# A change to a kernel

A Trainium2 kernel in raw Bass. Each change is traced through the code before it is run; then its result is given, and at the end why.

## The inputs

From the reference program:

~~~python
D_MODEL = 1024
BATCH = 1
SEQ = 512
DEPTH = 1
DEC_BATCH = 8
DEC_SEQ = 8
PAST_LEN = 512
PAGE_SIZE = 128
NSA_HEADS = 8
NSA_KV_HEADS = 2
NSA_GROUP = NSA_HEADS // NSA_KV_HEADS
HEAD_DIM = 64
CMP_LEN = 32
CMP_STRIDE = 16
CMP_HIDDEN = 4 * HEAD_DIM
SEL_BLOCK = 64
SEL_TOP = 16
WINDOW = 512
WIN_Q_BLOCK = 128
SEL_Q_BLOCK = 64
DN_HEADS = 8
DN_HEAD_DIM = 64
CONV_W = 4
DN_CHUNK = 64
NUM_BUCKETS = 32
MAX_DISTANCE = 128
N_GROUPS = 4
EXPERTS_PER_GROUP = 8
N_EXPERTS = N_GROUPS * EXPERTS_PER_GROUP
TOP_K_IN_GROUP = 2
D_EXPERT = D_MODEL // 4
EPS = 1e-6
NEG_INF = -1e30
F32 = jnp.float32
NSA_Q_DIM = NSA_HEADS * HEAD_DIM
NSA_KV_DIM = NSA_KV_HEADS * HEAD_DIM
DN_DIM = DN_HEADS * DN_HEAD_DIM
DN_CONV_DIM = 3 * DN_DIM
MIX_WIDTH = NSA_Q_DIM + DN_DIM
IN_SPLITS = (NSA_Q_DIM, NSA_KV_DIM, NSA_KV_DIM, NSA_KV_DIM, NSA_KV_DIM, NSA_KV_DIM, NSA_KV_DIM,
             3 * NSA_HEADS, DN_CONV_DIM, DN_HEADS, DN_HEADS, DN_DIM)
IN_DIM = sum(IN_SPLITS)
~~~

The reference program's inputs, by name, type and shape:

~~~text
x_prompt: float32 [1, 512, 1024]
x_sample: float32 [8, 8, 1024]
cache_cmp_k: float32 [1, 40, 128, 2, 64]
cache_cmp_v: float32 [1, 40, 128, 2, 64]
cache_sel_k: float32 [1, 40, 128, 2, 64]
cache_sel_v: float32 [1, 40, 128, 2, 64]
cache_win_k: float32 [1, 8, 512, 2, 64]
cache_win_v: float32 [1, 8, 512, 2, 64]
state_delta: float32 [1, 8, 8, 64, 64]
state_conv: float32 [1, 8, 3, 1536]
page_table: int32 [8, 4]
c_prompt: float32 [1, 1024]
c_sample: float32 [8, 1024]
rel_bias: float32 [32, 8]
w_ada: float32 [1, 1024, 6144]
b_ada: float32 [1, 6144]
norm_mix_g: float32 [1, 1024]
norm_ffn_g: float32 [1, 1024]
w_in: float32 [1, 1024, 3368]
cmp_pos_k: float32 [1, 32, 64]
cmp_w1_k: float32 [1, 2048, 256]
cmp_w2_k: float32 [1, 256, 64]
cmp_pos_v: float32 [1, 32, 64]
cmp_w1_v: float32 [1, 2048, 256]
cmp_w2_v: float32 [1, 256, 64]
conv_w: float32 [1, 4, 1536]
dn_a_log: float32 [1, 8]
dn_dt_bias: float32 [1, 8]
dn_norm_g: float32 [1, 64]
w_out: float32 [1, 1024, 1024]
router_group_w: float32 [1, 1024, 4]
router_group_b: float32 [1, 4]
router_expert_w: float32 [1, 1024, 32]
router_expert_b: float32 [1, 32]
expert_w_gate: float32 [1, 32, 1024, 256]
expert_w_up: float32 [1, 32, 1024, 256]
expert_w_down: float32 [1, 32, 256, 1024]
final_norm_g: float32 [1024]
~~~

## The kernel

This version passes the check below. Parts that the changes do not touch are left out, as marked.

~~~python
from contextlib import ExitStack
import math
import numpy as np
import concourse.bass as bass
from concourse import mybir
F32 = mybir.dt.float32
I32 = mybir.dt.int32
ALU = mybir.AluOpType
ACT = mybir.ActivationFunctionType
AX = mybir.AxisListType.X
P = 128
D = 1024
KD = D // P
SEQ = 512
NB = 8
TS = 8
NTOK = SEQ + NB * TS
TILES = 5
PT = SEQ // P
# ... lines 20 to 24 left out
H = 8
KV = 2
G = H // KV
# ... lines 28 to 30 left out
NCMP = (SEQ - CMP_LEN) // CMP_STRIDE + 1
assert NCMP == (LS - CMP_LEN) // CMP_STRIDE + 1
CMP_HIDDEN = 256
BUCKETS = 32
# ... lines 35 to 51 left out
NSEQ = NB + 1
RB_C = 519
RB_W = 1040
STRIP = 896
VAR = [0] * PT + [1]
ROWS = [P] * PT + [NB * TS]
def bucket_edges():
    half = BUCKETS // 2
    edges, last = [], -1
    for n in range(RB_C + 1):
# ... lines 62 to 70 left out
        self.eng, self.sem, self.n = eng, sem, 0
# ... lines 72 to 83 left out
def stage_front(nc, m, sb, sem, t, outs):
# ... lines 85 to 105 left out
    for g in range(len(groups)):
        slot_dmas[g % 3].append(KD * KV if g == QG else 1)
    units = []
    for g, (c, w, chan) in enumerate(groups):
        for i in range(4 if chan else TILES):
            units.append((g, i))
    last_unit = [max(n for n, u in enumerate(units) if u[0] == g) + 1 for g in range(len(groups))]
    own = ["v" if n % 2 else "a" for n in range(len(units))]
    before = lambda n, e: sum(o == e for o in own[:n + 1])
    LAST_A = max(n for n, u in enumerate(units) if u[0] != QG and own[n] == "a")
# ... lines 116 to 121 left out
    strip = lambda j: slice(32 * j, 32 * j + NSEQ)
    with ExitStack() as ctx:
# ... lines 124 to 137 left out
        rbT = tb("rbT", [H, BUCKETS])
# ... lines 139 to 147 left out
        rrow = mix[0:H, D:D + 2 * RB_W].rearrange("p (v w) -> p v w", v=2)
        rowsB = mix[:, D + 2 * RB_W:2 * D + 2 * RB_W].rearrange("p (q n) -> p q n", q=2)
# ... lines 150 to 156 left out
        def evacuate(eng, n, copy, done):
            g, i = units[n]
            c, w, chan = groups[g]
            b = bank_of(n)
            if chan:
                if g == QG:
                    copy(m.qT[:, i, :].rearrange("p (b n) -> p b n", b=2), PS[:, b:b + 2, 0:HALF]).then_inc(done, 1)
                else:
                    ch = (g - 3) * 4 + i
                    copy(m.xc[:, ch, CW - 1:CW - 1 + HALF], PS[:, b, 0:HALF])
                    copy(m.xc[:, ch, CW - 1 + HALF:CW - 1 + SEQ], PS[:, b + 1, 0:SEQ - HALF])
                    copy(m.xc[:, ch, CW - 1 + SEQ:].rearrange("p (b j) -> p b j", j=TS + CW - 1)[:, :, CW - 1:],
                         PS[:, b + 1, SEQ - HALF:HALF].rearrange("p (b j) -> p b j", j=TS)).then_inc(done, 1)
# ... lines 170 to 182 left out
        def _(sp):
# ... lines 184 to 193 left out
            def weights(g):
# ... lines 195 to 197 left out
                if g == QG:
                    for k in range(KD):
                        for v in range(KV):
                            sp.dma_start(wring[:, g % 3, k, 0:512].rearrange("p (g v d) -> p g v d", v=KV, g=G)[:, :, v],
                                         wv[:, k, v * G * HD:(v + 1) * G * HD].rearrange("p (g d) -> p g d", g=G)).then_inc(w_in[g % 3], 16)
# ... lines 203 to 221 left out
            for j in range(4):
                sp.dma_start(rowsB[strip(j)], t["b_ada"][0, WA:].rearrange("(q j n) -> j q n", j=4, n=512)[j].partition_broadcast(NSEQ)).then_inc(bb_in, 16)
            for j in range(2):
                sp.dma_start(gain2[strip(j), :], t["norm_ffn_g"][0, j * 512:(j + 1) * 512].partition_broadcast(NSEQ)).then_inc(bb_in, 16)
# ... lines 226 to 241 left out
            for j in range(4):
                sp.dma_start(m.mod_dram.ap()[:, WA:].rearrange("s (q j n) -> j s q n", j=4, n=512)[j], rowsB[strip(j)]).then_inc(b_out, 16)
# ... lines 244 to 246 left out
        def _(pool):
# ... lines 248 to 260 left out
            for i, c in enumerate((HD, TS)):
# ... lines 262 to 295 left out
            pool.dma_start(m.rb_rep.ap()[0:P, :], rows[0].partition_broadcast(P)).then_inc(rb_out, 16)
            pool.dma_start(m.rb_rep.ap()[P:P + TS, :], rows[1].partition_broadcast(TS)).then_inc(rb_out, 16)
# ... lines 298 to 302 left out
        def _(act):
# ... lines 304 to 327 left out
            for c in range(2):
                act.wait_ge(a_ps, (c + 1) * KD)
                for j in range(2, 4):
                    nc.scalar.copy(rowsA[c][:, j * 256:(j + 1) * 256], PS[strip(j), 5, c * 256:(c + 1) * 256]).then_inc(row_a, 1)
                act.wait_ge(modT_ok, 2 * c + 2)
                act.wait_ge(hx_v, TILES)
                for k in range(c * KC, (c + 1) * KC, 2):
                    nc.scalar.activation(hT[:, k, 0:SEQ], hT[:, k, 0:SEQ], ACT.Identity, scale=modT[:, 1, k, 0:1], bias=modT[:, 0, k, 0:1]).then_inc(hT_a, 1)
            act.wait_ge(dch, 1)
            for n, (g, i) in enumerate(units):
# ... lines 338 to 345 left out
        def _(dve):
# ... lines 347 to 368 left out
            def prompt(k):
                V.tensor_scalar(hT[:, k, 0:SEQ], hT[:, k, 0:SEQ], modT[:, 1, k, 0:1], modT[:, 0, k, 0:1], ALU.mult, ALU.add).then_inc(hT_v, 1)
            for c in range(2):
                ks = slice(c * KC, (c + 1) * KC)
                dve.wait_ge(a_ps, (c + 1) * KD)
                for j in range(2):
                    V.tensor_copy(rowsA[c][:, j * 256:(j + 1) * 256], PS[strip(j), 5, c * 256:(c + 1) * 256]).then_inc(row_v, 1)
# ... lines 376 to 386 left out
                by_b = hT[:, ks, SEQ:].rearrange("p k (b j) -> p k b j", j=TS)
# ... lines 388 to 394 left out
            def bias_rows():
                dve.wait_ge(rb_in, 16)
                bias = Chain(dve, rb_ok)
                for v in range(2):
                    bias(V.memset(rrow[:, v, :], NEG))
                    for b in range(BUCKETS):
                        lo = edges[b]
                        hi = edges[b + 1] if b + 1 < BUCKETS else RB_C + 1
                        a, z = RB_C - hi + 1, RB_C - lo + 1
                        V.tensor_copy(rrow[:, v, a:z], rbT[:, b:b + 1].to_broadcast([H, z - a])).then_inc(rb_ok, 1)
                    bias.n += BUCKETS
                    dve.wait_ge(rb_ok, bias.n)
                bias(V.memset(rrow[:, 1, 0:RB_C - SEQ + 1], NEG))
            dve.wait_ge(hist_ps, 1)
            nh = NB * (CW - 1)
            for c in range(12):
                V.tensor_copy(m.xc[:, c, CW - 1 + SEQ:].rearrange("p (b j) -> p b j", j=TS + CW - 1)[:, :, 0:CW - 1],
                              PS[:, 6, c * nh:(c + 1) * nh].rearrange("p (b j) -> p b j", j=CW - 1)).then_inc(hist_ok, 1)
            V.tensor_copy(m.convwT[:, :, :], PS[:, 5, 0:12 * CW].rearrange("p (c j) -> p c j", j=CW)).then_inc(hist_ok, 1)
            for n, (g, i) in enumerate(units):
# ... lines 415 to 419 left out
                if n == ROWS_AFTER:
                    dve.wait_ge(bb_in, 96)
                    dve.wait_ge(b_ps, KD)
                    for j in range(4):
                        V.tensor_tensor(rowsB[strip(j)], PS[strip(j), 6:8, :], rowsB[strip(j)], ALU.add).then_inc(b_ok, 1)
                    dve.wait_ge(b_ok, 4)
                    for j in range(2):
                        V.scalar_tensor_tensor(out=rowsB[strip(j), 1, :], in0=rowsB[strip(j), 1, :], scalar=1.0, in1=gain2[strip(j), :],
                                               op0=ALU.add, op1=ALU.mult).then_inc(b_ok, 1)
        @block.tensor
        def _(pe):
# ... lines 431 to 446 left out
            def first_rows(c, q):
                pe.wait_ge(a_in[c][q], 32)
                for x in range(2):
                    k = 2 * q + x
                    for j in range(4):
                        last = MM(PS[strip(j), 5, c * 256:(c + 1) * 256], cT[:, k, :], homes[c][q][:, x, j // 2, j % 2 * 256:(j % 2 + 1) * 256], start=(k == 0), stop=(k == KD - 1))
# ... lines 453 to 503 left out
            def rest_rows(k):
# ... lines 505 to 507 left out
                for q in range(8):
                    last = MM(PS[strip(q % 4), 6 + q // 4, :], cT[:, k, :], slotB[k % 2][:, q * 512:(q + 1) * 512], start=(k == 0), stop=(k == KD - 1))
                last.then_inc(b_ps, 1)
            for n, (g, i) in enumerate(units):
# ... lines 512 to 549 left out
XS = CW - 1 + SEQ
# ... lines 551 to 554 left out
def load_pages(nc, eng, first, last, m, pool_rows, dst, done):
    with nc.Fori(first, last, engines=[eng.engine]) as b:
        for pg in range(PAGES):
            page = eng.value_load(m.pt[0:1, bass.ds(b * PAGES + pg, 1)], min_val=0, max_val=NPOOL - 1)
            eng.dma_start(dst[:, bass.ds(b * PAGES + pg, 1), :].rearrange("p o n -> p (o n)"),
                          pool_rows[0, bass.ds(page, 1)].rearrange("o p k d -> (o p) (k d)")).then_inc(done, 16)
def load_page_pairs(nc, eng, first, last, m, pools, dsts, done):
    with nc.Fori(first, last, engines=[eng.engine]) as b:
        for pg in range(PAGES):
            page = eng.value_load(m.pt[0:1, bass.ds(b * PAGES + pg, 1)], min_val=0, max_val=NPOOL - 1)
            for pool_rows, dst in zip(pools, dsts):
                eng.dma_start(dst[:, bass.ds(b * PAGES + pg, 1), :].rearrange("p o n -> p (o n)"),
                              pool_rows[0, bass.ds(page, 1)].rearrange("o p k d -> (o p) (k d)")).then_inc(done, 16)
def stage_middle(nc, m, sb, sem, t, outs):
# ... lines 569 to 591 left out
    with ExitStack() as ctx:
# ... lines 593 to 601 left out
        hb = tb("hb", [P, 2 * KV * NHC])
# ... lines 603 to 616 left out
        hid = mxf[:, x:x + KV * NHC * HCOL].rearrange("p (u n) -> p u n", n=HCOL)
        x += KV * NHC * HCOL
# ... lines 619 to 643 left out
        def _(pool):
# ... lines 645 to 656 left out
            nc.gpsimd.tensor_copy(hc[:, :, 0:CW - 1], m.xc[:, :, SEQ:SEQ + CW - 1]).then_inc(hc_ok, 1)
# ... lines 658 to 688 left out
        def _(act):
# ... lines 690 to 693 left out
            def channel(c):
                act.wait_ge(conv_ok, c + 1)
                nc.scalar.activation(m.yT[:, c, 0:SEQ], acc[:, c % 2, 0:SEQ], ACT.Silu).then_inc(silu_ok, 1)
                nc.scalar.activation(m.yT[:, c, SEQ:NTOK].rearrange("p (b j) -> p b j", j=TS),
# ... lines 698 to 707 left out
            def hidden(u):
# ... lines 709 to 711 left out
                if u == KV * NHC:
                    act.wait_ge(out_ps, 1)
                nc.scalar.activation(hid[:, u % (KV * NHC), :], PS[:, 2 + u % 2, 0:HCOL], ACT.Silu, bias=hb[:, u:u + 1]).then_inc(hid_ok, 1)
# ... lines 715 to 728 left out
            hidden(KV * NHC - 1)
            act.wait_ge(sq_used, QK // 2)
            nc.scalar.activation(inv, PS[:, 4:6, :].rearrange("p b n -> p (b n)")[:, 0:NPAD], ACT.Sqrt, bias=m.eps[:, 0:1]).then_inc(rt_ok, 1)
            act.wait_ge(hid_ps, KV * NHC)
# ... lines 733 to 760 left out
        def _(dve):
# ... lines 762 to 772 left out
            def take_positions(s):
                for v in range(KV):
# ... lines 775 to 799 left out
            dve.wait_ge(hid_ps, KV * NHC)
# ... lines 801 to 806 left out
            for v in range(KV):
# ... lines 808 to 840 left out
        def _(pe):
# ... lines 842 to 886 left out
            def hidden(u):
                s, v, c = u // (KV * NHC), u // NHC % KV, u % NHC
                if u == 0:
                    pe.wait_ge(selT_ok, 2)
                if c == 0:
                    pe.wait_ge(pos_x, KV * (s + 1))
# ... lines 893 to 920 left out
            for u in range(KV * NHC):
                hidden(u)
            turn_pages(1)
            pe.wait_ge(hid_ok, KV * NHC)
            pe.wait_ge(w2_in, 16 * 3)
            for v in range(KV):
# ... lines 927 to 930 left out
            for u in range(KV * NHC, 2 * KV * NHC):
# ... lines 932 to 936 left out
            for a, msk in enumerate((m.upinc, m.same)):
# ... lines 938 to 942 left out
            pe.wait_ge(hid_ok, 2 * KV * NHC)
            for q in range(NSEQ):
                for v in range(KV):
# ... lines 946 to 949 left out
def stage_delta(nc, m, sb, sem, t, outs):
# ... lines 951 to 982 left out
    with ExitStack() as ctx:
# ... lines 984 to 1191 left out
        def _(dve):
# ... lines 1193 to 1274 left out
            for x, pair in enumerate(PAIRS):
# ... lines 1276 to 1341 left out
        def _(pe):
# ... lines 1343 to 1479 left out
                swap(i)
                turn(i, 0)
            for x, pr in enumerate(PAIRS):
                if x in (6, 7, 8, 11):
                    from_state(CHUNK_AT[x])
                for y in pr:
                    level_p(*y)
                if x in (0, 2, 4):
                    prep_a(2 + x // 2)
                elif x in (1, 3, 5):
                    prep_c(2 + x // 2)
                if x == 5:
                    products(1)
                elif x == 10:
                    products(3)
                if x in (5, 10):
                    from_state(CHUNK_AT[x])
                level_t(*pr[0])
                if x in CHUNK_AT:
                    to_state(CHUNK_AT[x])
                for y in pr[1:]:
                    level_t(*y)
                if x in (0, 2, 4):
                    prep_b(2 + x // 2)
                if x == 4:
                    turn(2, 0)
                    products(0)
                    turn(3, 0)
                elif x == 9:
                    turn(4, 0)
                    products(2)
                else:
                    for y in TURNED[x + 1]:
                        turn(*y)
                if x in (1, 3):
                    swap(2 + x // 2)
                elif x == 8:
                    swap(PT)
            turn_out(0)
            from_state(6)
            products(4)
            to_state(6)
            turn_out(1)
            from_state(7)
            to_state(7)
            turn_out(2)
            pe.wait_ge(ss_in, 32)
            pe.wait_ge(w_ok, PT + 1)
            pe.wait_ge(u_ok, PT + 1)
            for mm in range(M4):
                for b in range(NB):
                    for e in range(2):
                        last = MM(PS[0:R, 4 + e, mm * HD:(mm + 1) * HD], wm[half[e], mm, b * R:(b + 1) * R], Ss[half[e], b, mm, :], start=(b == 0), stop=(b == NB - 1))
            last.then_inc(ws_ps, 1)
            pe.wait_ge(qg_ok, PT + 1)
            pe.wait_ge(o_ok, C2)
            pe.wait_ge(s_ok, C2)
            for mm in range(M4):
                for b in range(NB):
                    for e in range(2):
                        last = MM(PS[0:R, 6 + e, mm * HD:(mm + 1) * HD], qgm[half[e], mm, b * R:(b + 1) * R], Ss[half[e], b, mm, :],
                                  start=(mm == 0 and b == 0), stop=False, skip_group_check=True)
            last.then_inc(qs_ps, 1)
            pe.wait_ge(qs_ps, 1)
            pe.wait_ge(v_ok, C2 + 1)
            for e, mm, _ in blocks[::2]:
                last = MM(PS[0:R, 6 + e, mm * HD:(mm + 1) * HD], qk[0:R, PT, blk(e, mm)], vf[0:R, head(e, mm)], start=False, stop=True, skip_group_check=True)
            last.then_inc(so_ps, 1)
            pe.wait_ge(u_ok, PT + 1)
            pe.wait_ge(o_T, 3)
            keep_busy(nc, PS[:, 5, :], m.ident[:, :], m.yT[:, 0, 0:512], 2)
            pe.wait_ge(vm_v, 1)
            pe.wait_ge(vm_a, NB // 2)
            for mm in range(M4):
                for e in range(2):
                    last = MM(PS[half[e], mm, :], kg[0:R, PT, head(e, mm)], vm[:, :, head(e, mm)], start=True, stop=True)
                last.then_inc(su_ps, 1)
            turn_out(3)
            keep_busy(nc, PS[:, 5, :], m.ident[:, :], m.yT[:, 0, 0:512], 2)
            turn_out(PT)
# ... lines 1560 to 1573 stand in the diff
    SLOTS = 4
    TURN, VALUES, TAKE, FINISH, KEYS = 3, 4, 5, 6, 3
    width = lambda u: NCMP if units[u][1] == CMP else (units[u][2] + 1) * P if units[u][0] == "p" else LS
    out_of = lambda u: units[u][2] + (PT if units[u][0] == "s" else 0)
    first = lambda u: u == 0 or out_of(u) != out_of(u - 1)
    ends = lambda u: u == NU - 1 or out_of(u) != out_of(u + 1)
    key_units = [u for u in range(NU) if units[u][0] == "s" and units[u][1] != CMP]
    KRING = 3
    def key_pieces(s):
        if s == 0:
            return [("kp", SEL, 0)]
        if s == 1:
            return [("kp", WIN, 0)]
        if s == 2:
            return [("kn", SEL, 0), ("kn", WIN, 0)]
        return [("ks", s + KEYS, r) for r in range(2)] if s + KEYS in key_units else []
    def turn_pieces(u):
        kind, br, a, g = units[u]
        if kind == "p":
            return [("t", u, x) for x in range((a + 2) // 2)]
        return [("t", u, x) for x in range(2 if kind == "c" or br != CMP else 1)]
    STEPS = NU + FINISH
    pieces = []
    for s in range(STEPS):
        pieces += key_pieces(s)
        if 0 <= s - TURN < NU:
            pieces += turn_pieces(s - TURN)
        if s >= FINISH and units[s - FINISH][0] == "s" and ends(s - FINISH):
            pieces.append(("o", s - FINISH, 0))
    by_act = lambda p: p[0] in ("t", "o") or p == ("kp", WIN, 0)
    taken = lambda n: sum(by_act(p) == by_act(pieces[n]) for p in pieces[:n + 1])
    at = lambda p: pieces.index(p)
    last_of = lambda u: at(turn_pieces(u)[-1])
    with ExitStack() as ctx:
        def tb(name, shape):
            return ctx.enter_context(nc.sbuf_tensor(name, shape, F32))
        strip = m.late[:, 0:H * STRIP].rearrange("p (h n) -> p h n", h=H)
        KTs, KTp, KTn = tb("KTs", [P, KRING, 2, PAST]), tb("KTp", [P, 2, SEQ]), tb("KTn", [P, 2, NB * TS])
        prb = tb("prob", [P, 2, 2, SEQ])
        pTb = tb("probT", [P, 2, 8 * P])
        Qs = tb("Qs", [P, NB, H * TS])
        gate = tb("gate", [P, TILES, 24])
        gateS = tb("gateS", [P, NB // 2, 3])
        mx, l, gr = tb("mx", [P, SLOTS, H]), tb("l", [P, SLOTS, H]), tb("gr", [P, SLOTS, H])
        oS = tb("oS", [P, 2, HD])
        block = ctx.enter_context(nc.Block())
        rows = [slice(0, HD), slice(HD, P)]
        def prob(u):
            x = u % SLOTS
            w = width(u)
            dead = m.z[:, 2 * (x - 2):2 * (x - 1), ZA:]
            if units[u][0] == "p":
                return prb[:, x, :, 0:w] if x < 2 else dead[:, :, 0:w]
            one = prb[:, x].rearrange("p v n -> p (v n)") if x < 2 else dead[:, 0]
            return one[:, 0:H * NCMP].rearrange("p (h n) -> p h n", n=NCMP) if units[u][0] == "c" else one[:, 0:w]
        pT = lambda u: pTb[:, u % 2, :]
# ... lines 1630 to 1637 stand in the diff
            sp.wait_ge(sg, 3)
            sp.dma_start(m.gate_dram.ap(), gate[0:NB * TS, PT, :]).then_inc(gate_out, 16)
            sp.wait_ge(m.state_out, 16 * 2 * (DNH // 2))
            selected(0)
            sp.dma_start(m.pages[:, WIN_K], window("cache_win_k")).then_inc(wink_in, 16)
            sp.wait_ge(gate_out, 16)
            for r in range(2):
                for h in range(H):
                    sp.dma_start(gateS[64 * r + TS * h:64 * r + TS * h + TS, :, :],
                                 m.gate_dram.ap().rearrange("(q r t) (h c) -> r h t q c", r=2, t=TS, c=3)[r, h]).then_inc(gate_in, 16)
            for r in range(2):
                for v in range(2):
                    for h in range(H):
                        sp.dma_start(m.biasS[64 * r + TS * h:64 * r + TS * h + TS, v, :],
                                     bass.AP(m.rb_rep, v * P * H * RB_W + h * RB_W + RB_C - PAST, [[H * RB_W - 1, TS], [1, LS]])).then_inc(bias_in, 16)
            sp.dma_start(m.V[:, 1], window("cache_win_v")).then_inc(winv_in, 16)
            sp.wait_ge(m.rows_out, 16 * (10 + 4 * NB))
            sp.dma_start(m.Vn[:, 0], outs[13][0].rearrange("b s k d -> s b (k d)")).then_inc(new_in, 16)
            sp.dma_start(m.Vn[:, 1], outs[15][0, :, PAST - TS:PAST].rearrange("b s k d -> s b (k d)")).then_inc(new_in, 16)
            for a in range(1, NB // 2):
                selected(a)
            sp.wait_ge(s_ok, PT * (2 * G + 1))
            load_w_out(sp, m, t)
        @block.gpsimd
        def _(pool):
            G_ = nc.gpsimd
            link = Chain(pool, pchain)
            link(G_.memset(Qs[:, :, :], 0.0))
            for v in range(KV):
                q = Qs[rows[v], :, v * G * TS:(v + 1) * G * TS].rearrange("p b (g t) -> p b g t", g=G)
                src = m.qT[rows[v], :, SEQ:].rearrange("p g (b t) -> p b g t", t=TS)
                for b in range(NB):
                    last = G_.tensor_copy(q[:, b], src[:, b])
                link(last) if v == 0 else last.then_inc(qs_ok, 1)
            pool.wait_ge(qs_ok, 1)
            for u in range(NU):
                kind, br, a, g = units[u]
                x, w = u % SLOTS, width(u)
                n = dict(p=KV, c=H, s=1)[kind]
                by_head = gate[:, min(a, PT), :].rearrange("p (h c) -> p h c", c=3)[:, :, br]
                of = gateS[:, a, br:br + 1] if kind == "s" else by_head[:, g::G] if kind == "p" else by_head
                if u == key_units[0] - 1:
                    pool.wait_ge(gate_in, 16 * 2 * H)
                pool.wait_ge(gr_ok, u + 1)
                link(G_.tensor_tensor(gr[:, x, 0:n], gr[:, x, 0:n], of, ALU.mult))
                by = gr[:, x, 0:1].to_broadcast([P, w]) if kind == "s" else gr[:, x, 0:n].unsqueeze(2).to_broadcast([P, n, w])
                G_.tensor_tensor(prob(u), prob(u), by, ALU.mult).then_inc(n_ok, 1)
        @block.scalar
        def _(act):
            gates = Chain(act, sg)
            gates(nc.scalar.activation(gate[:, :, :], m.z[:, :, Z_GL:Z_GL + 24], ACT.Exp, scale=-1.0))
            def soften(u):
                kind, br, a, g = units[u]
                x = u % SLOTS
                act.wait_ge(mx_ok, u + 1)
                if kind == "p":
                    for v in range(KV):
                        row = prob(u)[:, v]
                        last = nc.scalar.activation(row, row, ACT.Exp, scale=-1.0, bias=mx[:, x, v:v + 1], accum_out=l[:, x, v:v + 1])
                elif kind == "c":
                    last = nc.scalar.activation(prob(u), prob(u), ACT.Exp, scale=-1.0)
                else:
                    last = nc.scalar.activation(prob(u), prob(u), ACT.Exp, scale=-1.0, bias=mx[:, x, 0:1], accum_out=l[:, x, 0:1])
                last.then_inc(e_ok, 1)
            def take_turned(u):
                kind, br, a, g = units[u]
                for piece in turn_pieces(u):
                    n, x = at(piece), piece[2]
                    b = PS[:, 4 + n % 2, :]
                    act.wait_ge(pt_ps, n + 1)
                    if u >= 2:
                        act.wait_ge(o_ps, u - 1)
                    if kind == "p":
                        k = KV * P * min(2, a + 1 - 2 * x)
                        nc.scalar.copy(pT(u)[:, x * 4 * P:x * 4 * P + k], b[:, 0:k]).then_inc(pt_a, 1)
                    elif kind == "c":
                        nc.scalar.copy(pT(u)[0:NCMP, x * 4 * P:(x + 1) * 4 * P], b[0:NCMP, :]).then_inc(pt_a, 1)
                    elif br == CMP:
                        nc.scalar.copy(pT(u)[0:NCMP, 0:P], b[0:NCMP, 0:P]).then_inc(pt_a, 1)
                    elif x == 0:
                        nc.scalar.copy(pT(u)[:, 0:4 * P], b).then_inc(pt_a, 1)
                    else:
                        nc.scalar.copy(pT(u)[0:TS, 4 * P:5 * P], b[0:TS, 0:P]).then_inc(pt_a, 1)
            def take_outputs(u):
                a = units[u][2]
                n = at(("o", u, 0))
                act.wait_ge(pt_ps, n + 1)
                for e in range(2):
                    last = nc.scalar.copy(m.mixT[rows[e], 0:4, SEQ + 2 * a * TS:SEQ + 2 * (a + 1) * TS].rearrange("p m (r t) -> p r m t", r=2),
                                          PS[rows[e], 4 + n % 2, 0:P].rearrange("p (r m e t) -> p e r m t", r=2, e=2, t=TS)[:, e])
                last.then_inc(pt_a, 1)
            for s in range(STEPS):
                if s == 1:
                    n = at(("kp", WIN, 0))
                    act.wait_ge(pt_ps, n + 1)
                    nc.scalar.copy(KTp[:, 1, :], PS[:, 4 + n % 2, :]).then_inc(pt_a, 1)
                if 1 <= s <= NU:
                    soften(s - 1)
                if 0 <= s - TURN < NU:
                    take_turned(s - TURN)
                if s >= FINISH and units[s - FINISH][0] == "s" and ends(s - FINISH):
                    take_outputs(s - FINISH)
        @block.vector
        def _(dve):
            V = nc.vector
            link = Chain(dve, chain)
            def take_keys(s):
                for piece in key_pieces(s):
                    kind, u, r = piece
                    if by_act(piece):
                        continue
                    n = at(piece)
                    dve.wait_ge(pt_ps, n + 1)
                    b = PS[:, 4 + n % 2, :]
                    if kind == "kp":
                        V.tensor_copy(KTp[:, 0, :], b).then_inc(pt_v, 1)
                    elif kind == "kn":
                        V.tensor_copy(KTn[:, u - 1, :], b[:, 0:NB * TS]).then_inc(pt_v, 1)
                    else:
                        k = key_units.index(u)
                        if k >= KRING:
                            dve.wait_ge(s_ps, key_units[k - KRING] + 1)
                        V.tensor_copy(KTs[:, k % KRING, r, :], b).then_inc(pt_v, 1)
            def scores(u):
                kind, br, a, g = units[u]
                x, w, b0 = u % SLOTS, width(u), 2 * (u % 2)
                dve.wait_ge(s_ps, u + 1)
                if u >= SLOTS:
                    dve.wait_ge(pt_ps, last_of(u - SLOTS) + 1)
                dst = prob(u)
# ... lines 1768 to 1779 stand in the diff
                    if u == key_units[0] - 1:
                        dve.wait_ge(bias_in, 16 * 4 * H)
                    src = PS[:, b0:b0 + 2, :].rearrange("p b n -> p (b n)")[:, 0:w]
                    b = m.biasS[:, 0, cmp_keys(0)] if br == CMP else m.biasS[:, br - 1, 0:w]
                    top = mx[:, x, 0:1]
                V.scalar_tensor_tensor(out=four(dst) if kind == "c" else dst, in0=src, scalar=-SCALE, in1=b, op0=ALU.mult, op1=ALU.subtract).then_inc(s_ok, 1)
                if u:
                    share(u - 1)
                dve.wait_ge(s_ok, u + 1)
                least = V.tensor_reduce(top, dst, AX, ALU.min)
                if kind == "c":
                    link(least)
                    least = V.tensor_tensor(dst, dst, mx[:, x, :].unsqueeze(2).to_broadcast([P, H, w]), ALU.subtract)
                least.then_inc(mx_ok, 1)
            def share(u):
                kind, br, a, g = units[u]
                x = u % SLOTS
                n = dict(p=KV, c=H, s=1)[kind]
                dve.wait_ge(e_ok, u + 1)
                if kind == "c":
                    link(V.tensor_reduce(l[:, x, :], prob(u), AX, ALU.add))
                V.reciprocal(gr[:, x, 0:n], l[:, x, 0:n]).then_inc(gr_ok, 1)
            def outputs(u):
                kind, br, a, g = units[u]
                dve.wait_ge(o_ps, u + 1)
                b = PS[:, 6 + out_of(u) % 2, :]
                if kind == "p":
                    for v in range(KV):
                        for e in range(2):
                            last = V.tensor_copy(m.mixT[rows[e], 2 * v:2 * v + 2, a * P:(a + 1) * P], b[rows[v]].rearrange("p (c e n) -> p e c n", e=2, n=P)[:, e])
                else:
                    if a:
                        dve.wait_ge(pt_ps, at(("o", u - 3, 0)) + 1)
                    for r in range(2):
                        for v in range(KV):
                            q = slice(r * 64 + v * G * TS, r * 64 + (v + 1) * G * TS)
                            last = V.tensor_copy(oS[q], b[q, v * HD:(v + 1) * HD].unsqueeze(1).to_broadcast([G * TS, 2, HD]))
                last.then_inc(o_ok, 1)
            take_keys(0)
            dve.wait_ge(sg, 1)
            V.tensor_scalar(gate[:, :, :], gate[:, :, :], 1.0, None, ALU.add).then_inc(sg, 1)
            dve.wait_ge(sg, 2)
            V.reciprocal(gate[:, :, :], gate[:, :, :]).then_inc(sg, 1)
            dve.wait_ge(sg, 3)
            V.tensor_scalar(gate[:, 0, 0::3], gate[:, 0, 0::3], m.seen[:, 0:1], None, ALU.mult).then_inc(sg, 1)
            dve.wait_ge(sg, 4)
            for s in range(STEPS):
                if s:
                    take_keys(s)
                if s < NU:
                    scores(s)
                elif s == NU:
                    share(s - 1)
                if 0 <= s - TAKE < NU and ends(s - TAKE):
                    outputs(s - TAKE)
        @block.tensor
        def _(pe):
            MM = nc.tensor.matmul
            def free(n):
                if n >= 2:
                    pe.wait_ge(pt_a if by_act(pieces[n - 2]) else pt_v, taken(n - 2))
            def keys(s):
                for piece in key_pieces(s):
                    kind, u, r = piece
                    n = at(piece)
                    free(n)
                    br = u if kind != "ks" else units[u][1]
                    zc = 256 if br == SEL else 512
                    bank = PS[:, 4 + n % 2, :]
                    if kind == "ks":
                        pe.wait_ge(*((sel_in[units[u][2]], 16 * 4 * PAGES) if br == SEL else (wink_in, 16)))
                    if kind == "kn":
                        last = nc.tensor.transpose(bank[:, 0:NB * TS], m.z[0:NB * TS, PT, zc:zc + P], m.ident[0:NB * TS, 0:NB * TS])
                    else:
                        for j in range(4):
                            src = m.z[:, j, zc:zc + P] if kind == "kp" else m.pages[:, (SEL_K, WIN_K)[br - 1], (2 * units[u][2] + r) * PAGES + j, :]
                            last = nc.tensor.transpose(bank[:, j * P:(j + 1) * P], src, m.ident[:, :])
                    last.then_inc(pt_ps, 1)
            def scores(u):
                kind, br, a, g = units[u]
                b0, w = 2 * (u % 2), width(u)
# ... lines 1861 to 1867 stand in the diff
                elif kind == "c":
                    for h in range(G):
                        for v in range(KV):
                            last = MM(PS[:, b0 + v, h * NCMP:(h + 1) * NCMP], m.qT[rows[v], h, a * P:(a + 1) * P], m.kcT[rows[v], 0:NCMP], start=True, stop=True)
                else:
                    if br == CMP and a == 0:
                        pe.wait_ge(qs_ok, 1)
                    for r in range(2):
                        b = 2 * a + r
                        if br == CMP:
                            last = MM(PS[rows[r], b0, 0:NCMP], Qs[:, b, :], m.kcT[:, (1 + b) * NCMP:(2 + b) * NCMP], start=True, stop=True)
                        else:
                            if r == 0:
                                pe.wait_ge(pt_v, taken(at(("ks", u, 1))))
                            MM(PS[rows[r], b0, :], Qs[:, b, :], KTs[:, key_units.index(u) % KRING, r, :], start=True, stop=True)
                    if br != CMP:
                        for r in range(2):
                            b = 2 * a + r
                            last = MM(PS[rows[r], b0 + 1, 0:TS], Qs[:, b, :], KTn[:, br - 1, b * TS:(b + 1) * TS], start=True, stop=True)
                last.then_inc(s_ps, 1)
            def turn(u):
                kind, br, a, g = units[u]
                pe.wait_ge(n_ok, u + 1)
                for piece in turn_pieces(u):
                    n, x = at(piece), piece[2]
                    free(n)
                    bank = PS[:, 4 + n % 2, :]
                    if kind == "p":
                        for j in range(2 * x, min(2 * x + 2, a + 1)):
                            for v in range(KV):
                                q = 2 * (j - 2 * x) + v
                                last = nc.tensor.transpose(bank[:, q * P:(q + 1) * P], prob(u)[:, v, j * P:(j + 1) * P], m.ident[:, :])
                    elif kind == "c":
                        for h in range(G):
                            last = nc.tensor.transpose(bank[0:NCMP, h * P:(h + 1) * P], prob(u)[:, x * G + h, :], m.ident[:, :])
                    elif br == CMP:
                        last = nc.tensor.transpose(bank[0:NCMP, 0:P], prob(u), m.ident[:, :])
                    elif x == 0:
                        for j in range(4):
                            last = nc.tensor.transpose(bank[:, j * P:(j + 1) * P], prob(u)[:, j * P:(j + 1) * P], m.ident[:, :])
                    else:
                        last = nc.tensor.transpose(bank[0:TS, 0:P], prob(u)[:, PAST:LS], m.ident[:, :])
                    last.then_inc(pt_ps, 1)
            def values(u):
                kind, br, a, g = units[u]
                pe.wait_ge(pt_a, taken(last_of(u)))
                if first(u) and out_of(u) >= 2:
                    pe.wait_ge(o_ok, out_of(u) - 1)
                bank = PS[:, 6 + out_of(u) % 2, :]
                if kind == "p":
                    x = 384 if br == SEL else 640
                    for j in range(a + 1):
                        for v in range(KV):
                            last = MM(bank[rows[v], g * P:(g + 1) * P], m.z[:, j, x + v * HD:x + (v + 1) * HD], pT(u)[:, (KV * j + v) * P:(KV * j + v + 1) * P],
                                      start=(br == SEL and g == 0 and j == 0), stop=(br == WIN and j == a), skip_group_check=True)
                elif kind == "c":
                    for v in range(KV):
                        last = MM(bank[rows[v], :], vc(0)[:, v * HD:(v + 1) * HD], pT(u)[0:NCMP, v * 4 * P:(v + 1) * 4 * P], start=False, stop=False, skip_group_check=True)
                else:
                    if br == SEL and a == 0:
                        pe.wait_ge(new_in, 32)
                    if br == WIN and a == 0:
                        pe.wait_ge(winv_in, 16)
                    for j in range(1 if br == CMP else 5):
                        for r in range(2):
                            b = 2 * a + r
                            kw = NCMP if br == CMP else P if j < 4 else TS
                            val = vc(1 + b) if br == CMP else m.V[:, br - 1, b * PAGES + j, :] if j < 4 else m.Vn[:, br - 1, b, :]
                            last = MM(bank[rows[r], 0:P], pT(u)[0:kw, j * P + r * 64:j * P + (r + 1) * 64], val,
                                      start=(br == CMP), stop=(br == WIN and j == 4), skip_group_check=True)
                last.then_inc(o_ps, 1)
            def finish(u):
                n = at(("o", u, 0))
                free(n)
                pe.wait_ge(o_ok, out_of(u) + 1)
                nc.tensor.transpose(PS[:, 4 + n % 2, 0:P], oS[:, :, :].rearrange("p u d -> p (u d)"), m.ident[:, :]).then_inc(pt_ps, 1)
            for s in range(STEPS):
                keys(s)
                if s == 0:
                    keep_busy(nc, PS[:, 7, :], m.ident[:, :], m.qT[:, 0, 0:512], 2)
# ... lines 1948 to 1953 left out
                if s >= FINISH and units[s - FINISH][0] == "s" and ends(s - FINISH):
# ... lines 1955 to 1985 left out
def stage_moe(nc, m, sb, sem, t, outs):
# ... lines 1987 to 2002 left out
    with ExitStack() as ctx:
# ... lines 2004 to 2062 left out
        def _(sp):
# ... lines 2064 to 2070 left out
            def load_gate_up(n):
# ... lines 2072 to 2077 left out
                else:
                    e, skip = expert(n)
                    sp.dma_start(wg, t["expert_w_gate"][0, bass.ds(e, 1)].rearrange("o (p k) n -> p (o k) n", k=KD), **skip).then_inc(done, 16)
                    sp.dma_start(wu, t["expert_w_up"][0, bass.ds(e, 1)].rearrange("o (p k) n -> p (o k) n", k=KD), **skip).then_inc(done, 16)
            def load_down(n):
# ... lines 2083 to 2087 left out
                else:
                    e, skip = expert(n)
                    sp.dma_start(wd, t["expert_w_down"][0, bass.ds(e, 1)].rearrange("o (p c) n -> p (o c) n", c=DC), **skip).then_inc(done, 16)
# ... lines 2091 to 2137 left out
        def _(pool):
# ... lines 2139 to 2159 left out
            def gather(n):
# ... lines 2161 to 2163 left out
                pool.indirect_dma_start(xr(n), None, m.h2_dram.ap(), bass.IndirectOffsetOnAxis(ap=ids[:, 0, j:j + 1], axis=0),
                                        bounds_check=NTOK + NT - 1, oob_is_err=False).then_inc(r_in[n % XR], 16)
            def scatter(n):
                pool.wait_ge(yr_ok, n + 1)
                j = tile_of(n)
                pool.indirect_dma_start(m.ys_dram.ap(), bass.IndirectOffsetOnAxis(ap=ids[:, 1, j:j + 1], axis=0), yr(n), None,
# ... lines 2170 to 2178 left out
        def _(pe):
            MM = nc.tensor.matmul
            def y(i):
# ... lines 2182 to 2190 left out
                else:
                    for c in range(8):
                        for half, side in enumerate((R, Q)):
# ... lines 2194 to 2556 left out
def build(nc, ins, outs):
    t = ins
    with ExitStack() as ctx:
# ... lines 2560 to 2562 left out
        def sem(name):
            held.append(nc.alloc_semaphore(name))
            return held[-1]
# ... lines 2566 to 2578 left out
        m.before = sb("before", [P, P])
# ... lines 2580 to 2589 left out
        m.rb_dram = nc.dram_tensor("rb_dram", [2, H, RB_W], F32)
        m.rb_rep = nc.dram_tensor("rb_rep", [P + TS, H * RB_W], F32)
        m.mod_dram = nc.dram_tensor("mod_dram", [NSEQ, 6 * D], F32)
        with ExitStack() as att:
            m.z = att.enter_context(nc.sbuf_tensor("z", [P, TILES, ZW], F32))
            m.qT = att.enter_context(nc.sbuf_tensor("qT", [P, G, NTOK], F32))
            m.kcT = att.enter_context(nc.sbuf_tensor("kcT", [P, NSEQ * NCMP], F32))
            with ExitStack() as dn:
# ... lines 2598 to 2606 left out
                m.xc = dn.enter_context(nc.sbuf_tensor("xc", [P, 12, CW - 1 + SEQ + NB * (TS + CW - 1)], F32))
# ... lines 2608 to 2633 left out
_OUTS = ([(1, SEQ, D), (NB, TS, D)] + [(1, 1, SEQ, KV, HD)] * 6 + [(1, 1, DNH, HD, HD), (1, 1, CW - 1, CONVD)]
         + [(1, NB, TS, KV, HD)] * 4 + [(1, NB, PAST, KV, HD)] * 2 + [(1, NB, DNH, HD, HD), (1, NB, CW - 1, CONVD)])
def kernel(**inputs):
# ... lines 2637 to 2646 left out
    outs = [nc.dram_tensor(f"out_{i}_dram", s, _mybir.dt.float32, kind="ExternalOutput").ap() for i, s in enumerate(_OUTS)]
# ... lines 2648 to 2650 left out
~~~

## The check

Each version is built for the chip and then run in the instruction-level simulator with its race detector on. The run must end, and the outputs must be finite and agree with the reference within bounds. A version can fail by a data race, a semaphore race, a deadlock, NaN or inf, wrong values, a read of memory that it has not written, or a refusal by the build. The simulator fills memory that was never written with NaN and refuses most reads of bytes that still belong to an earlier tile.

## Change 1, to the kernel above

~~~diff
--- before.py
+++ after.py
@@ -1560,14 +1560,14 @@
             keep_busy(nc, PS[:, 6, :], m.ident[:, :], m.yT[:, 0, 0:512], 2)
 def stage_attention(nc, m, sb, sem, t, outs):
     PS = m.PS
-    strip_in = [sem(f"a_strip_in{k}") for k in range(5)]
+    strip_in = [sem(f"a_strip_in{g}") for g in range(G)]
     sel_in, wink_in, winv_in, new_in, bias_in = [sem(f"a_sel_in{a}") for a in range(NB // 2)], sem("a_wink_in"), sem("a_winv_in"), sem("a_new_in"), sem("a_bias_in")
     gate_out, gate_in, sg, qs_ok = sem("a_gate_out"), sem("a_gate_in"), sem("a_sg"), sem("a_qs_ok")
     s_ps, s_ok, mx_ok, e_ok, gr_ok, n_ok, pt_ps, pt_a, pt_v = [sem("a_" + x) for x in ("s_ps", "s_ok", "mx_ok", "e_ok", "gr_ok", "n_ok", "pt_ps", "pt_a", "pt_v")]
     o_ps, o_ok, chain, pchain = [sem("a_" + x) for x in ("o_ps", "o_ok", "chain", "pchain")]
     CMP, SEL, WIN = 0, 1, 2
     units = []
-    for i in range(PT):
+    for i in reversed(range(PT)):
         units += [("p", SEL, i, g) for g in range(G)] + [("c", CMP, i, 0)] + [("p", WIN, i, g) for g in range(G)]
     units += [("s", br, a, 0) for a in range(NB // 2) for br in (CMP, SEL, WIN)]
     NU = len(units)
@@ -1630,8 +1630,8 @@
         vc = lambda q: m.z[0:NCMP, q // 2, q % 2 * P:(q % 2 + 1) * P]
         @block.sync
         def _(sp):
-            for k, (lo, hi) in enumerate(((SEQ - P, SEQ), (SEQ, STRIP), (SEQ - 2 * P, SEQ - P), (P, 2 * P), (0, P))):
-                sp.dma_start(strip[:, :, lo:hi], bass.AP(m.rb_rep, RB_C - (SEQ - P) + lo, [[H * RB_W - 1, P], [RB_W, H], [1, hi - lo]])).then_inc(strip_in[k], 16)
+            for g in range(G):
+                sp.dma_start(strip[:, g::G, :], bass.AP(m.rb_rep, g * RB_W + RB_C - (SEQ - P), [[H * RB_W - 1, P], [G * RB_W, KV], [1, STRIP]])).then_inc(strip_in[g], 16)
             def selected(a):
                 load_page_pairs(nc, sp, 2 * a, 2 * a + 2, m, (t["cache_sel_k"], t["cache_sel_v"]), (m.pages[:, SEL_K], m.V[:, 0]), sel_in[a])
             window = lambda name: t[name][0].rearrange("b (g p) k d -> p (b g) (k d)", p=P)
@@ -1768,12 +1768,10 @@
                 c = SEQ - P - a * P
                 cmp_keys = lambda base: slice(base + CMP_LEN - 1, base + CMP_LEN + CMP_STRIDE * (NCMP - 1), CMP_STRIDE)
                 if kind == "p":
-                    if br == SEL and g == 0:
-                        dve.wait_ge(strip_in[a if a == 0 else a + 1], 16)
+                    if br == SEL and a == PT - 1:
+                        dve.wait_ge(strip_in[g], 16)
                     src, b, top = PS[:, b0:b0 + 2, 0:w], strip[:, g::G, c:c + w], mx[:, x, 0:KV]
                 elif kind == "c":
-                    if a == 0:
-                        dve.wait_ge(strip_in[1], 16)
                     four = lambda q: q.rearrange("p (v g) n -> p v g n", v=KV)
                     src, b, top = PS[:, b0:b0 + 2, 0:G * NCMP].rearrange("p v (g n) -> p v g n", g=G), four(strip[:, :, cmp_keys(c)]), mx[:, x, :]
                 else:
@@ -1861,7 +1859,7 @@
                 if u >= 2:
                     pe.wait_ge(s_ok, u - 1)
                 if kind == "p":
-                    if a == 0 and g == 0:
+                    if a == PT - 1 and g == 0:
                         pe.wait_ge(pt_v if br == SEL else pt_a, 1)
                     for v in range(KV):
                         last = MM(PS[:, b0 + v, 0:w], m.qT[rows[v], g, a * P:(a + 1) * P], KTp[rows[v], br - 1, 0:w], start=True, stop=True)
~~~

### Trace

1. The hunks, in order.
 - Semaphores: `strip_in` goes from five semaphores to `G` = 4, since H=8 and KV=2.
 - Units: `for i in reversed(range(PT))` makes the prompt tiles come as 3, 2, 1, 0. The sequence units keep their order. This touches everything indexed by `units`: `width`, `out_of`, `first`, `ends`, `pieces`, PSUM banks 6 and 7, `o_ok`.
 - sp: five column-range DMAs into `strip` become four DMAs, one per g, over heads `g::G` and all 896 columns.
 - DVE `scores`: the SEL wait becomes `br == SEL and a == PT - 1`, on `strip_in[g]`. The CMP wait on `strip_in[1]` is removed.
 - PE `scores`: the key wait moves from `a == 0` to `a == PT - 1`.

2. Is the new strip DMA in shape and in bounds? The destination `strip[:, g::G, :]` is [128, 2, 896]. The source pattern is [[H*RB_W-1, 128], [G*RB_W, 2], [1, 896]]. For head g + 4v the offset is g·1040 + v·4160 + 135, and 135+896 = 1031 fits within 1040. The step of H*RB_W−1 takes 127 back at p=127, giving 8, still inside the head's row. The old pieces used base RB_C−(SEQ−P)+lo with a head step of RB_W, so the values per column are the same. The rows of `rb_rep` are written in an earlier stage, and the ordering there is the same as for the old DMAs. Shape and bounds agree.

3. Do the strip reads have waits? The new order is unit 0 = ("p", SEL, 3, 0), units 1 to 3 = SEL 3 with g 1 to 3, unit 4 = ("c", CMP, 3, 0), units 5 to 8 = WIN 3. For unit g (0 to 3) DVE runs `dve.wait_ge(strip_in[g], 16)` before its `scalar_tensor_tensor` reads `strip[:, g::G, c:c+w]`, where c = 512−128−384 = 0 and w = 512. Each semaphore belongs to one DMA, and 16 is its full count. Unit 4 reads all heads through `strip[:, :, cmp_keys(0)]`; by then the same engine has passed all four waits. Later tiles use c = 128, 256, 384. The furthest CMP column at c=384 ends at 384+32+16·30 = 896, in range. The removed wait is covered by the four.

4. Do the key reads have waits? PE at unit 0 (SEL, a=3, g=0) waits `pt_v` ≥ 1. The first DVE-taken piece is ("kp", SEL, 0), copied in `take_keys(0)`. At unit 5 (WIN, a=3, g=0) PE waits `pt_a` ≥ 1, and the first Act-taken piece is ("kp", WIN, 0), put in `pieces` at s=1, before any turned piece (s ≥ 3). Both are the first increments of their semaphores in engine order. Each wait is now on the first use of its key buffer.

5. How do pieces and ring slots fare with wide units first? Pieces 0 and 1 are kp, 2 and 3 are kn, 4 and 5 are unit 0's two turn pieces ((3+2)//2 = 2), 6 and 7 unit 1's. `free(5)` waits on `pt_v` for piece 3, taken(3) = 3, which DVE's `take_keys(2)` supplies. `pT` is 8·128 = 1024 columns; unit 0 fills two parts of 4·128. `prob(2)` and `prob(3)` now lie in `m.z[..., ZA:]` with w=512 from the start; earlier that width came with tile 3. The definition of ZA is left out. The `gates` activation, an early reader of `m.z`, is ordered ahead because DVE waits `sg` ≥ 4 before any `scores`. Nothing here deadlocks.

6. What do the output counters do? `out_of = lambda u: units[u][2] + (PT if ... "s" else 0)` is unchanged, so units 0 to 8 have out_of = 3, units 9 to 17 have 2, 18 to 26 have 1, 27 to 35 have 0, and the sequence units 4 to 7. `first(0)` is True. PE `values(0)` holds:
 `if first(u) and out_of(u) >= 2: pe.wait_ge(o_ok, out_of(u) - 1)`.
 With out_of(0) = 3 this is `o_ok` ≥ 2, before any value matmul. In the old order unit 0 had out_of 0 and no wait; tile 2 waited for 1, tile 3 for 2, which counted finished outputs exactly because tile number equalled position.

7. Can `o_ok` reach 2 by then? Its only printed increment is `last.then_inc(o_ok, 1)` at the end of DVE `outputs(u)`, one per call. DVE calls it when `ends(s - TAKE)`. The first u with `ends` is 8, at s = 13. `outputs(8)` opens with `dve.wait_ge(o_ps, 9)`. `o_ps` is incremented at the end of `values`, one per unit, on PE. PE stands in `values(0)` with `o_ps` = 0. So `o_ok` ≥ 2 needs two outputs, the first of which needs `values(0..8)` complete, while `values(0)` itself waits. Even one output would not be enough for the value 2.

8. Could a left-out line raise `o_ok`? It is allocated in this stage as `sem("a_o_ok")`, and the bodies of sp, pool, act, DVE and the helper functions of PE that use it are printed. The lines left out near the end of the PE loop dispatch these helpers and follow the stage's `finish`; anything on PE after `values(0)` cannot run ahead of it, as a wait stands in that engine's own instruction stream. The loop closes inside the printed lines.

9. How far do the others get? Act at `take_turned(2)` waits `o_ps` ≥ 1 and stops. DVE soon stops in `scores` on `s_ps`, because PE issues no more. Pool stops on `gr_ok`. All engines stand still.

10. Other places with the new order: out_of 0 is followed by out_of 4, and both map to bank 6 (`6 + out_of(u) % 2`). The wait at out_of 4 is `o_ok` ≥ 3, which does not cover the fourth output, so DVE's copy of tile 0 from bank 6 and the first sequence matmul into bank 6 would be unordered by that line. That lies behind unit 27 and is never reached.

11. Ranking: the bank-6 reuse is a possible race much later. The wait in `values(0)` is certain on every schedule and stands at the first value product, before any race found here. The strip and key waits are sound. The forecast is a deadlock between PE's `o_ok` ≥ 2 and DVE's `o_ps` ≥ 9.

Verdict before the run: it deadlocks (chance of passing: 2 in 100).

### Result

The version deadlocked.

~~~text
DeadlockException: Deadlock detected!
simulate(): machine quiescent with 49 timeline(s) still parked — deadlock:
  core 0 I-5746: parked on SemWait { wait: SyncWait { sync_type: semaphore, id: 123, ant_name: Some("a_s_ok"), wait_mode: sem_ge_imm, wait_value: Some(36), wait_reg: None }, receive_overhead_ns: 0 }
  core 0 I-5787: parked on SemWait { wait: SyncWait { sync_type: semaphore, id: 126, ant_name: Some("a_gr_ok"), wait_mode: sem_ge_imm, wait_value: Some(5), wait_reg: None }, receive_overhead_ns: 35 }
  core 0 I-5992: parked on SemWait { wait: SyncWait { sync_type: semaphore, id: 128, ant_name: Some("a_pt_ps"), wait_mode: sem_ge_imm, wait_value: Some(9), wait_reg: None }, receive_overhead_ns: 4 }
[cut]
~~~

## Trying a fix

Steps 6, 7 and 10 cover it. PE in `values(0)` leaves `a_pt_ps` at 8, so Act parks on 9; Pool waits for `a_gr_ok` 5, sp for `a_s_ok` 36. `out_of` must again be the output's position, which mends waits and banks together.

~~~diff
--- before.py
+++ after.py
@@ -1575,5 +1575,5 @@
     TURN, VALUES, TAKE, FINISH, KEYS = 3, 4, 5, 6, 3
     width = lambda u: NCMP if units[u][1] == CMP else (units[u][2] + 1) * P if units[u][0] == "p" else LS
-    out_of = lambda u: units[u][2] + (PT if units[u][0] == "s" else 0)
+    out_of = lambda u: PT + units[u][2] if units[u][0] == "s" else PT - 1 - units[u][2]
     first = lambda u: u == 0 or out_of(u) != out_of(u - 1)
     ends = lambda u: u == NU - 1 or out_of(u) != out_of(u + 1)
~~~

Tiles 3, 2, 1, 0 get positions 0 to 3 and the sequence outputs keep 4 to 7. `values(0)` no longer waits, later waits count the output two positions back, and banks 6 and 7 alternate, also from tile 0 to the first sequence output. `first`, `ends` and `finish` still fit. The remaining risk is a second order-dependent fault, such as a left-out consumer of `mixT` or an overlap in `ZA:`; the printed piece and ring counts show none. Chance of passing: 90 in 100.

The patched version passed the check.

The run confirms that positions in `out_of` cure the deadlock; the patched version was not run on a chip. It also cures the bank-6 slip, adds no order beyond the counts and gives up no part of the change. The forecast's "`values(0)` no longer waits" is false: `pe.wait_ge(pt_a, taken(last_of(u)))` still stands there. That `a_pt_ps` halts at 8 rests on PE's left-out dispatch order, a likely reading.

## Why change 1 failed

The rule comes from the code: a wait on a running count needs that many increments that do not depend on anything the waiting engine does after the wait. Before the change the ascending tile order protected these lines, because tile index and output position were the same number. A chip would likely hang too: the Trainium skill's "Debugging Trainium Hangs" names unsatisfiable semaphore waits as a cause.

The trace in hindsight. The forecast was right for the real cause; steps 6 and 7 decided it.

Step 9 is false in "Act at `take_turned(2)` waits `o_ps` ≥ 1 and stops": the code first runs `act.wait_ge(pt_ps, n + 1)` with n = 8, so Act stops there, as the message shows.

Recounted and holding: 135, 1031, 896, `free(5)` with taken 3, and `ends` first at unit 8, step 13.

Step 10's bank-6 gap is real in the failing version, hidden behind the deadlock. It does not exist in the patched version: out_of 4 there waits `o_ok` ≥ 3, which covers the output at position 2, the last user of bank 6.

Step 8 is false in "The loop closes inside the printed lines": lines 1948 to 1953 and the lines after `if s >= FINISH ...` are left out, so neither PE's full dispatch nor the end of its loop is printed. Step 8 leans on these lines. Its conclusion needs that `outputs` on DVE holds the one printed increment of `o_ok`, and that these left-out lines hold none. Step 5 leaves ZA unseen.

To carry over. When a loop order changes, check each index that also serves as a position in a semaphore count or a ring, here `out_of` in `pe.wait_ge(o_ok, out_of(u) - 1)`, by computing each wait value against the increments that can precede it, and by checking that the value covers the last use of the bank or slot that the wait guards.
